# A change to a kernel

A Trainium2 kernel in raw Bass. Each change is traced through the code before it is run; then its result is given, and at the end why.

## The inputs

From the reference program:

~~~python
D_MODEL = 1024
BATCH = 1
SEQ = 128
DEPTH = 2
DEC_BATCH = 1
DEC_SEQ = 256
PAST_LEN = 128
GRID_W = 64
N_BRANCH = 4
BRANCH_W = D_MODEL // 4
HEAD_DIM = 64
Q_BLOCK = 128
NA_HEADS = BRANCH_W // HEAD_DIM
NA_WIN_R = 8
NA_WIN_C = 16
SWA_HEADS = BRANCH_W // HEAD_DIM
SWA_KV_HEADS = SWA_HEADS // 2
SWA_WINDOW = 128
SWA_BLOCK = 128
HY_WIDTH = BRANCH_W
HY_ORDER = 2
HY_FREQS = 16
HY_EMB = 1 + 2 * HY_FREQS
HY_HIDDEN = 64
HY_MIN_DECAY = 3.07
HY_MAX_DECAY = 15.35
DIFF_HD = 32
DIFF_HEADS = BRANCH_W // (2 * DIFF_HD)
D_FF = 128 * ((8 * D_MODEL // 3 + 127) // 128)
ROPE_BASE = 10000.0
EPS = 1e-6
NEG = -1e30
N_MOD = 9
NA_W = 3 * NA_HEADS * HEAD_DIM
SWA_QW = SWA_HEADS * HEAD_DIM
SWA_KVW = SWA_KV_HEADS * HEAD_DIM
SWA_W = SWA_QW + 2 * SWA_KVW
HY_IN_W = 3 * HY_WIDTH
DIFF_W = 3 * DIFF_HEADS * 2 * DIFF_HD
GATE_W = N_BRANCH * D_MODEL
SPLIT_IDX = (NA_W, NA_W + SWA_W, NA_W + SWA_W + HY_IN_W, NA_W + SWA_W + HY_IN_W + DIFF_W)
IN_W = SPLIT_IDX[-1] + GATE_W
~~~

The reference program's inputs, by name, type and shape:

~~~text
x_prompt: float32 [1, 128, 1024]
x_sample: float32 [1, 256, 1024]
cache_na_k: float32 [1, 2, 4, 128, 64]
cache_na_v: float32 [1, 2, 4, 128, 64]
cache_swa_k: float32 [1, 2, 2, 128, 64]
cache_swa_v: float32 [1, 2, 2, 128, 64]
cache_diff_k: float32 [1, 2, 4, 128, 64]
cache_diff_v: float32 [1, 2, 4, 128, 64]
c: float32 [1, 1024]
c_ctx: float32 [1024]
w_ada: float32 [2, 1024, 9216]
b_ada: float32 [2, 9216]
norm_ffn1: float32 [2, 1024]
norm_mix: float32 [2, 1024]
norm_ffn2: float32 [2, 1024]
final_norm: float32 [1024]
ffn1_w1: float32 [2, 1024, 2816]
ffn1_w3: float32 [2, 1024, 2816]
ffn1_w2: float32 [2, 2816, 1024]
ffn2_w1: float32 [2, 1024, 2816]
ffn2_w3: float32 [2, 1024, 2816]
ffn2_w2: float32 [2, 2816, 1024]
w_in: float32 [2, 1024, 6912]
w_branch: float32 [2, 4, 256, 1024]
w_out: float32 [2, 1024, 1024]
na_rpb: float32 [2, 4, 15, 31]
swa_sink: float32 [2, 4]
hy_short_w: float32 [2, 3, 768]
hy_short_b: float32 [2, 768]
hy_w1: float32 [2, 33, 64]
hy_b1: float32 [2, 64]
hy_w2: float32 [2, 64, 64]
hy_b2: float32 [2, 64]
hy_w3: float32 [2, 64, 1024]
hy_sin_freq: float32 [2, 64]
hy_log_decay: float32 [2, 1024]
hy_skip: float32 [2, 2, 256]
diff_lambda: float32 [2, 4, 32]
diff_subln: float32 [2, 64]
~~~

## The kernel

This version passes the check below. Parts that the changes do not touch are left out, as marked.

~~~python
import math
from contextlib import ExitStack
import numpy as np
import concourse.bass as bass
from concourse import mybir
F32 = mybir.dt.float32
F32R = mybir.dt.float32r
ALU = mybir.AluOpType
ACT = mybir.ActivationFunctionType
AX_X = mybir.AxisListType.X
D, T_CTX, T_DEN, DEPTH, PAST = 1024, 128, 256, 2, 128
GRID_W, WIN_R, WIN_C = 64, 8, 16
D_FF = 2816
P = 128
T = T_CTX + T_DEN
TB = T // P
# ... lines 17 to 21 left out
HY_FREQS, HY_EMB, HY_HID = 16, 33, 64
GROUPS = ((0, T_CTX), (T_CTX, T))
# ... lines 24 to 28 left out
FILTER_TILES = 15
NA_EARLY = 1
LAGS = (0, 0, 2, 6)
THIRDS = (8, 8, 6)
SH1, SC1, G1, SH2, SC2, G2, SH3, SC3, G3 = range(N_MOD)
# ... lines 34 to 45 stand in the diff
K_NTN = K_SP + P
K_TM = K_NTN + 3
K_COLS = K_TM + 3
K_LATE = K_COLS
K_ALL = K_LATE + 1024
# ... lines 51 to 54 left out
V_SHORT = V_FIN + C
V_SKIP = V_SHORT + DEPTH * 24
V_MLP = V_SKIP + DEPTH * 4
# ... lines 58 to 66 left out
    def __init__(self, kind, n0, tiles, l=0, which=0, hp=0, ffn=0, q=0, third=0, iters=0, first=False):
        self.kind, self.n0, self.tiles, self.l, self.which, self.hp = kind, n0, tiles, l, which, hp
        self.ffn, self.q, self.third, self.iters, self.first = ffn, q, third, iters, first
def phases():
    out, n = [], 0
    def add(kind, tiles=0, **more):
# ... lines 73 to 114 left out
    for n0 in MIX_N0:
# ... lines 116 to 119 left out
def parts(tiles):
    return [(*t, part) for t in tiles for part in range(PARTS)]
def paced(tiles, side):
    out = []
    scale = len(tiles) / sum(x for x in side if not isinstance(x, tuple))
    at, done = 0.0, 0
    for x in side:
        if isinstance(x, tuple):
            out.append(x)
            continue
        at += x * scale
        upto = min(len(tiles), int(at + 0.5))
        out += tiles[done:upto]
        done = upto
    return out + tiles[done:]
def attention_steps(*kinds):
    units = [(kind, w) for kind in kinds for w in range(6)]
    out, waiting, turned = [], None, None
# ... lines 138 to 141 left out
    for kind, w in units:
        if turned is not None:
            values(turned)
            turned = None
        if waiting is not None:
            out.append(("turn", *waiting))
            turned, waiting = waiting, None
            if kind == DF:
                out.append(1.2)
                values(turned)
                turned = None
        out.append(("scores", kind, w))
        if kind == DF:
# ... lines 155 to 163 left out
            turned = (kind, w)
# ... lines 165 to 191 left out
        tile = s[0] in ("proj", "fused", "out")
# ... lines 193 to 211 left out
def mix_plan():
    fil = [0.5, ("sinmlp", 0), 8.0, ("sinmlp", 1), 5.5]
    for o in range(2):
        for tk in range(TB):
            if (3 * o + tk) % 2 == 0:
                fil.append(("pair", (3 * o + tk) // 2))
            fil += [("taps", o, tk), 2.6, ("tapadd", o, tk), 0.8, ("tapsum", o, tk), 0.2]
        fil += [("scale", o), 3.0, ("filter", o, 0), ("filter", o, 1), 1.6, ("filter", o, 2), 0.8]
    proj = [("proj", k) for k in range(N_PROJ)]
# ... lines 221 to 227 stand in the diff
            rest.append(s)
            if turns and s[0] == "scores":
                rest.append(turns.pop(0))
        elif turns and rest[-1][0] == "probs":
            rest += [s / 2, turns.pop(0), s / 2]
        else:
# ... lines 234 to 249 stand in the diff
    out = [parts([("out", c)]) for c in range(C)]
    plan += out[0][:PARTS - 1] + out[1][:1] + out[0][PARTS - 1:] + out[1][1:] + [("xsquare", 0)]
    for c in range(2, C):
        plan += out[c] + [("xsquare", c - 1)]
    return staged(plan)
def build(nc, w_main, w_fused, w_ada, c_rep, consts, vecs, lam, x_in, rope, bias, logdecay, kctx, vctx, mlp_w, mlp_w3, zt, dft,
          y_out, nk, nv):
    ctx = ExitStack()
    with ctx:
        def sb(name, shape, dt=F32):
            return ctx.enter_context(nc.sbuf_tensor(name, shape, dt))
        def sem(name):
            return ctx.enter_context(nc.semaphore(name))
# ... lines 263 to 266 left out
        kk = sb("kk", [P, K_COLS])
        vv = sb("vv", [P, V_COLS])
        mod = sb("mod", [P, N_MOD * C, 2])
        coef = sb("coef", [P, 3, C, 2])
        modb = sb("modb", [P, 2, C, 2])
        kt = sb("kt", [P, 5, 512])
        q_swa = sb("q_swa", [P, 2, T])
        vt = sb("vt", [P, 4, 640])
        areaM, areaE, areaF = sb("areaM", [P, 3072]), sb("areaE", [P, 3072]), sb("areaF", [P, 3072])
        pr = sb("pr", [P, 2, T])
        prT = sb("prT", [P, T + 2])
        diag = prT[:, 0:T].rearrange("p (b t) -> p b t", b=TB)
        rstd_row, rstd_one = prT[:, 0:T], prT[:, 0:T + 2]
        with nc.sbuf_tensor("o_hi", [P, 2, 2, T], F32R) as o_hi, nc.sbuf_tensor("o_lo", [P, 2, 2, T], F32R) as o_lo:
# ... lines 281 to 286 stand in the diff
        hy = areaG[:, 0:7 * T].rearrange("p (j t) -> p j t", t=T)
        q_df = areaG[:, 7 * T:9 * T].rearrange("p (j t) -> p j t", t=T)
        q_na = areaG[:, 9 * T:11 * T].rearrange("p (j t) -> p j t", t=T)
        v_all = areaG[:, 11 * T:16 * T].rearrange("p (j t) -> p j t", t=T)
        k_tok = areaG[:, 11 * T:11 * T + 640].rearrange("p (j t) -> p j t", t=P)
        ths = (q_na, q_na, q_na, areaE[:, 0:2 * T].rearrange("p (j t) -> p j t", t=T))
        late = areaG[:, 11 * T:11 * T + 1024]
        gateds = (None, v_all[:, 3:5, :], v_all[:, 3:5, :], areaE[:, 2 * T:4 * T].rearrange("p (j t) -> p j t", t=T))
        h_f = areaM[:, :].rearrange("p (c t) -> p c t", t=T)
# ... lines 296 to 301 stand in the diff
        spec = areaE[:, 768:2304].rearrange("p (f s c) -> p f s c", f=TB, s=2)
        spec_t = areaE[:, 2304:2816].rearrange("p (s c) -> p s c", s=2)
        sub_n, sub_o = areaE[:, 2304:2304 + T], areaE[:, 2304 + T:2304 + 2 * T]
        sq = areaF[:, :].rearrange("p (c t) -> p c t", t=T)
# ... lines 306 to 328 left out
        ident = kk[:, K_ID:K_ID + P]
        ones = kk[:, K_ONES:K_ONES + P]
        eps = kk[:, K_EPS:K_EPS + 1]
        bank0, bank1, ps_br, ps_o = (ctx.enter_context(nc.psum_tensor(n, [P, 512], F32)) for n in ("bank0", "bank1", "ps_br", "ps_o"))
        ps_att = ctx.enter_context(nc.psum_tensor("ps_att", [P, 4, 512], F32))
        banks = [bank0, bank1, ps_att[:, 0, :], ps_att[:, 1, :]]
        ps_s, ps_t = ps_att[:, 2, :], ps_att[:, 3, :]
# ... lines 336 to 340 left out
        vecs_in, xn_ready = sem("vecs_in"), sem("xn_ready")
        taps_h, spec_prod, half_ready = sem("taps_h"), sem("spec_prod"), sem("half_ready")
        consts_in, raw_in = sem("consts_in"), [sem(f"raw_in{i}") for i in range(RING)]
        hi_ready, lo_ready, tile_done, drained = sem("hi_ready"), sem("lo_ready"), sem("tile_done"), sem("drained")
        cond_act, rows_in, rows_act = sem("cond_act"), sem("rows_in"), sem("rows_act")
        head_in = [sem(f"head_in{i}") for i in range(HEAD_SLOTS)]
        pad_zero, head_used, head_row = sem("pad_zero"), sem("head_used"), sem("head_row")
        pick_ready, head_done, head_mod, head_coef = sem("pick_ready"), sem("head_done"), sem("head_mod"), sem("head_coef")
        sq_sum = sem("sq_sum")
        coef_ready, raw_hi, raw_lo, raw_used = sem("coef_ready"), sem("raw_hi"), sem("raw_lo"), sem("raw_used")
        g_hi_ready, row_ready, late_in = sem("g_hi_ready"), sem("row_ready"), sem("late_in")
        ada_in, ada_done = [sem(f"ada_in{i}") for i in range(ADA_SLOTS)], sem("ada_done")
        silu_done, gf_ready, g_lo_ready = sem("silu_done"), sem("gf_ready"), sem("g_lo_ready")
        sq_ready, ss_ready, rms_ready = sem("sq_ready"), sem("ss_ready"), sem("rms_ready")
        diag_ready, rstd_ready = sem("diag_ready"), sem("rstd_ready")
        h_ready, h_hi_ready, h_lo_ready = sem("h_ready"), sem("h_hi_ready"), sem("h_lo_ready")
        dve_order, act_order = sem("dve_order"), sem("act_order")
        lam_exp, lam_dot = sem("lam_exp"), sem("lam_dot")
        mlp_in, tables_in = sem("mlp_in"), sem("tables_in")
        filt_in, ctx_in, bias_ready = sem("filt_in"), sem("ctx_in"), sem("bias_ready")
        mlp_mm, mlp_arg, mlp_sin = sem("mlp_mm"), sem("mlp_arg"), sem("mlp_sin")
        taps_mm, win_ready, taps_ready, abs_ready, sum_mm = (sem("taps_mm"), sem("win_ready"), sem("taps_ready"),
                                                             sem("abs_ready"), sem("sum_mm"))
        scale_ready, filt_mm, filt_ready = sem("scale_ready"), sem("filt_mm"), sem("filt_ready")
        t_ready, t_free = sem("t_ready"), sem("t_free")
        rot_ready, rope_done = sem("rot_ready"), sem("rope_done")
        vk_ready, vk_free, sink_ready = sem("vk_ready"), sem("vk_free"), sem("sink_ready")
        scores_ready, max_ready, exp_done, probs_ready = (
            sem("scores_ready"), sem("max_ready"), sem("exp_done"), sem("probs_ready"))
        values_done, o_hi_ready, o_lo_ready = sem("values_done"), sem("o_hi_ready"), sem("o_lo_ready")
# ... lines 371 to 376 stand in the diff
        T_PER = len(t_index)
        U_PER = 18
        def pair_no(l, ty, w):
            return U_PER * l + 6 * ty + w
# ... lines 381 to 383 left out
        def turns_before(step):
            done = [t_index[s] + 1 for s in plan[:plan.index(step)] if s in t_index]
# ... lines 386 to 394 left out
        tiles = {("proj", k): k for k in range(RAW_TILES)}
        for step in plan:
            if step[0] in ("proj", "fused", "out"):
                tiles.setdefault(step[:-1], len(tiles))
        def tile_of(step):
# ... lines 400 to 405 stand in the diff
            return FB * p.q + sum(THIRDS[:p.third])
        def vcol(i):
            return vv[:, i:i + 1]
        block = ctx.enter_context(nc.Block())
        group_of = {m0 + k: g for g, (_, m0, count) in enumerate(ADA_GROUPS) for k in range(count)}
# ... lines 411 to 414 left out
        def _(sp):
            def load(base, src):
# ... lines 417 to 419 left out
                sp.dma_start(raw[:, slot, 0:width(base)], src).then_inc(raw_in[slot], 16)
# ... lines 421 to 441 left out
            sp.dma_start(kk[:, 0:K_EARLY], consts[:, 0:K_EARLY]).then_inc(consts_in, 16)
# ... lines 443 to 451 left out
            for n in range(3, N_TILES):
# ... lines 453 to 462 left out
                if n == RING:
                    sp.dma_start(kk[:, K_EARLY:K_COLS], consts[:, K_EARLY:K_COLS]).then_inc(tables_in, 16)
# ... lines 465 to 471 left out
        def _(act):
            order = [0]
            def link(ins):
                order[0] += 1
                ins.then_inc(act_order, 1)
                act.wait_ge(act_order, order[0])
# ... lines 478 to 491 left out
            def x_square(c, drained_at):
                if drained_at is None:
                    act.wait_ge(consts_in, 32)
                else:
                    act.wait_ge(drained, drained_at)
# ... lines 497 to 503 left out
            def raw_norm(p):
# ... lines 505 to 509 left out
                act.activation(rstd_row, ps_o[:, 0:T], ACT.Sqrt, bias=eps, scale=1.0 / D).then_inc(rms_ready, 1)
# ... lines 511 to 554 left out
            def up(p):
                def high(i):
                    if p.q:
                        act.wait_ge(gf_ready, fcount(p) + i - FB + 1)
                    else:
                        act.wait_ge(drained, p.n0 + 2 * i + 2)
                    act.activation(g_hi[:, i, :], gf[:, i % 2, 0:T], ACT.Copy).then_inc(g_hi_ready, 1)
                for j in range(p.tiles):
# ... lines 563 to 565 left out
                    if p.q == 0 and j % 2 == 0:
# ... lines 567 to 569 left out
                        if fcount(p) + i >= 2:
                            act.wait_ge(drained, n - 2)
                        act.activation(sil[:, s, 0:T], bank(n)[:, 0:T], ACT.Silu).then_inc(silu_done, 1)
                    elif p.q and j % 2:
                        act.wait_ge(drained, n)
# ... lines 575 to 595 left out
            def mix(p):
# ... lines 597 to 599 left out
                for step in plan:
# ... lines 601 to 607 left out
                    elif kind == "gate":
                        at, i, n = p.n0 + tile_of(step), step[1], step[2]
                        act.wait_ge(tile_done, at + 1)
                        act.wait_ge(drained, at - 1)
# ... lines 612 to 616 left out
                    elif kind == "sinmlp":
                        rows = slice(0, HY_HID * (step[1] + 1))
                        act.wait_ge(mlp_arg, 2 * l + step[1] + 1)
                        act.activation(fg[rows, :], q_df[rows, 0, :], ACT.Sin).then_inc(mlp_sin, 1)
                    elif kind == "taps":
                        _, o, tk = step
# ... lines 623 to 630 left out
                    elif kind == "tapsum":
                        _, o, tk = step
# ... lines 633 to 644 left out
                    elif kind == "scores":
# ... lines 646 to 648 left out
                        for hh in range(2):
# ... lines 650 to 654 left out
                            for m in range(2 if ty == DF else 1):
                                dst = pr_2 if m else pr
# ... lines 657 to 707 left out
        def _(dve):
            order = [0]
            def link(ins):
                order[0] += 1
                ins.then_inc(dve_order, 1)
                dve.wait_ge(dve_order, order[0])
# ... lines 714 to 763 left out
            def raw_norm(p):
# ... lines 765 to 778 left out
                def drain(j):
                    dst, s = proj_place(j)
# ... lines 781 to 801 left out
            def norm(p):
# ... lines 803 to 806 left out
                def reciprocal_root():
                    dve.wait_ge(rms_ready, k + 1)
                    link(dve.reciprocal(inv_rms, rms))
                    dve.tensor_tensor(diag, ident.unsqueeze(1).broadcast_to([P, TB, P]), inv_rms.unsqueeze(2).broadcast_to([P, TB, P]),
                                      ALU.mult).then_inc(diag_ready, 1)
                if k == 0:
                    dve.wait_ge(consts_in, 32)
                    dve.tensor_reduce(pick, ident.rearrange("p (i m) -> p m i", m=32)[:, 0:2, :], AX_X, ALU.add).then_inc(pick_ready, 1)
# ... lines 815 to 821 left out
                def scaled(c):
                    dve.tensor_tensor(sq[:, c, :], x[:, c, :], ps_o[:, 0:T], ALU.mult).then_inc(xn_ready, 1)
                if p.which == 3:
                    for c in range(C):
                        dve.scalar_tensor_tensor(h_f[:, c, :], x[:, c, :], vcol(V_FIN + c), ps_o[:, 0:T], ALU.mult, ALU.mult).then_inc(y_fin, 1)
# ... lines 827 to 830 left out
                dve.tensor_copy(mod[:, 0:ADA_FIRST, :], ps_br[:, 0:2 * ADA_FIRST].rearrange("p (a g) -> p a g", g=2)).then_inc(head_mod, 1)
# ... lines 832 to 839 left out
            def h_low(count, src, c):
                dve.wait_ge(h_hi_ready, count + 1)
                dve.tensor_tensor(g_lo[:, c, :], src, g_hi[:, c, :].bitcast(F32), ALU.subtract).then_inc(h_lo_ready, 1)
            def up(p):
                for j in range(p.tiles):
# ... lines 845 to 848 left out
                    if p.q and j % 2 == 0:
# ... lines 850 to 852 left out
                        dve.tensor_tensor(sil[:, s, :], b[:, 0:T + 2], rstd_one, ALU.mult).then_inc(drained, 1)
                        if j:
                            gate_up(p, f - 1)
                    elif p.q:
                        dve.wait_ge(tile_done, n + 1)
                        dve.wait_ge(g_lo_ready, f - 1)
                        dve.tensor_tensor(gf[:, s, :], b[:, 0:T + 2], rstd_one, ALU.mult).then_inc(drained, 1)
                    elif j % 2:
# ... lines 861 to 864 left out
                        dve.tensor_tensor(gf[:, s, 0:T], sil[:, s, 0:T], b[:, 0:T], ALU.mult).then_inc(drained, 2)
# ... lines 866 to 868 left out
            def gate_up(p, f):
# ... lines 870 to 872 left out
                dve.wait_ge(drained, p.n0 + 2 * i + 2)
# ... lines 874 to 889 left out
            def add_to_x(n, c):
# ... lines 891 to 894 left out
                last.then_inc(drained, 1)
# ... lines 896 to 935 left out
            def mix(p):
# ... lines 937 to 939 left out
                for step in plan:
# ... lines 941 to 948 left out
                    elif kind == "proj":
# ... lines 950 to 953 left out
                        dst, s = proj_place(k)
                        dve.tensor_scalar(dst, bank(p.n0 + k)[:, 0:T], s, None, ALU.mult).then_inc(drained, 1)
                    elif kind == "gate":
# ... lines 957 to 961 left out
                        if i == 0:
                            dst = merged[:, n, :]
                        else:
                            dst = gateds[i][:, n % 2, :]
                            if n >= 2 or i > 1:
                                dve.wait_ge(merged_done, a - 1)
                        dve.scalar_tensor_tensor(dst, ths[i][:, n % 2, :], 1.0, ps_br[:, 0:T], ALU.add, ALU.mult).then_inc(drained, 1)
                        if i:
                            dve.wait_ge(drained, at + 1)
                            if a:
                                dve.wait_ge(merged_done, a)
                            dve.tensor_tensor(merged[:, n, :], merged[:, n, :], dst, ALU.add).then_inc(merged_done, 1)
                    elif kind == "merged":
                        if step[1] == 0:
                            dve.wait_ge(kv_out, 16 * 6 * (l + 1))
                        if step[1] == 1:
                            dve.wait_ge(drained, p.n0 + N_PROJ + 3 * C)
# ... lines 979 to 986 left out
                    elif kind == "sinmlp":
# ... lines 988 to 991 left out
                        rows = slice(0, HY_HID * (j + 1))
# ... lines 993 to 1000 left out
                    elif kind == "taps":
                        _, o, tk = step
# ... lines 1003 to 1005 left out
                        ins = dve.tensor_tensor(win, (ps_s, ps_br)[q % 2][:, :], win, ALU.mult)
                        if tk < 2:
                            link(ins)
                            ins = dve.tensor_scalar(win[:, 256:512], win[:, 256:512], kk[:, K_TM + tk:K_TM + tk + 1], None, ALU.mult)
                        ins.then_inc(taps_h, 1)
                    elif kind == "tapadd":
                        _, o, tk = step
                        dve.wait_ge(abs_ready, 6 * l + 3 * o + tk + 1)
                        dve.tensor_tensor(hab[:, 0:256], hab[:, 0:256], hab[:, 256:512], ALU.add).then_inc(half_ready, 1)
                    elif kind == "scale":
                        o = step[1]
                        dve.wait_ge(sum_mm, 6 * l + 3 * (o + 1))
                        for g, L in enumerate((T_CTX, T_DEN)):
                            order[0] += 1
                            dve.tensor_scalar(f_inv[:, g, :], ps_t[:, 256 * g:256 * (g + 1)], EPS, float(L), ALU.add, ALU.mult).then_inc(dve_order, 1)
                        dve.wait_ge(dve_order, order[0])
                        dve.reciprocal(f_inv, f_inv).then_inc(scale_ready, 1)
                    elif kind == "filter":
                        _, o, fc = step
                        q = 6 * l + 3 * o + fc
                        dve.wait_ge(filt_mm, q + 1)
                        dve.wait_ge(scale_ready, 2 * l + o + 1)
                        g = 0 if fc == 0 else 1
                        psx = (ps_o, ps_s)[q % 2][:, :].rearrange("p (s c) -> p s c", s=2)
                        inv = f_inv[:, g:g + 1, :].broadcast_to([P, 2, 256])
# ... lines 1031 to 1045 stand in the diff
                        k0, k1 = keys(b)
                        dve.wait_ge(scores_ready, pair_no(l, ty, w) + 1)
                        for hh in range(2):
                            ps, nm = att(ty, w, hh), column(8, ty, w, hh)
                            if ty == NA and b:
                                dve.wait_ge(bias_ready, l + 1)
                                link(dve.tensor_tensor(ps[:, 0:256], ps[:, 0:256], na_bias[:, b - 1, 2 * blk + hh, :], ALU.add))
                            if ty == SWA and b:
                                c0 = 128 if b == 1 else 0
                                link(dve.tensor_tensor(ps[:, c0:c0 + P], ps[:, c0:c0 + P], kk[:, K_SWM + P * (b - 1):K_SWM + P * b], ALU.add))
                            src = ps_att[:, 2 * hh:2 * hh + 2, 0:k1 - k0] if ty == DF else ps[:, 0:k1 - k0]
                            red = dve.tensor_reduce(nm, src, AX_X, ALU.max, negate=True)
# ... lines 1058 to 1063 left out
                    elif kind == "probs":
                        _, ty, w = step
                        nk_ = keys(unit(w)[1])[1] - keys(unit(w)[1])[0]
                        for hh in range(2):
                            dve.wait_ge(exp_done, 2 * pair_no(l, ty, w) + hh + 1)
                            rs, rr, dst = column(12, ty, w, hh), column(16, ty, w, hh), pr[:, hh, 0:nk_]
# ... lines 1070 to 1078 left out
                    elif kind == "outs":
# ... lines 1080 to 1082 left out
                        dve.tensor_tensor(o_lo[:, buf(br), blk, :], ps_o[:, 0:T], o_hi[:, buf(br), blk, :].bitcast(F32), ALU.subtract).then_inc(o_lo_ready, 1)
                    elif kind == "subinv":
# ... lines 1085 to 1088 left out
                        if b == TB - 1:
                            dve.scalar_tensor_tensor(sub_n, sub_o, tiny[:, 26 + l:27 + l], sub_n, ALU.mult, ALU.mult).then_inc(onorm_ready, 1)
                    elif kind == "subout":
                        blk = step[1]
                        dve.wait_ge(o_hi_ready, 8 * l + out_pair(3, blk) + 1)
                        dve.tensor_tensor(o_lo[:, buf(3), blk, :], sub_n, o_hi[:, buf(3), blk, :].bitcast(F32), ALU.subtract).then_inc(o_lo_ready, 1)
                    elif kind == "short":
# ... lines 1096 to 1098 left out
                        dve.wait_ge(drained, p.n0 + 16 + j + 1)
# ... lines 1100 to 1104 left out
                        if j in (0, 1):
                            dve.memset(tiny[:, 28:29], 0.0).then_inc(y_ready, 1)
                    elif kind == "spectrum":
                        _, o, fc = step
                        q = 6 * l + 3 * o + fc
                        Y = (ps_s, ps_o)[q % 2][:, :].rearrange("p (s c) -> p s c", s=2)
                        Fr, Fs = (filt[:, o, fc, s:s + 1, :].broadcast_to([P, 2, 256]) for s in range(2))
# ... lines 1112 to 1115 left out
                            dve.wait_ge(spec_ready, q)
                        dve.tensor_tensor(spec[:, fc], Y, Fr, ALU.mult)
                        dve.tensor_tensor(spec_t, Y, Fs, ALU.mult).then_inc(spec_prod, 1)
                    elif kind == "conv":
# ... lines 1120 to 1133 stand in the diff
                elif p.kind == "up":
                    up(p)
                elif p.kind == "down":
                    down(p)
                    dve.wait_ge(drained, p.n0 + p.tiles)
                else:
                    mix(p)
                    dve.wait_ge(drained, p.n0 + p.tiles)
        @block.gpsimd
        def _(pool):
            def up(p):
                with pool.Fori(0, p.iters) as i:
                    for s in range(2):
# ... lines 1147 to 1149 left out
                        pool.tensor_tensor(g_lo[:, at, :].rearrange("p a t -> p (a t)"), gf[:, s, 0:T],
                                           g_hi[:, at, :].rearrange("p a t -> p (a t)").bitcast(F32), ALU.subtract).then_inc(g_lo_ready, 1)
            def norm(p):
                k = nidx(p)
                for c in range(1, C if is_raw(p) else C - 1):
# ... lines 1155 to 1157 left out
                    pool.tensor_tensor(sq[:, 0, :], sq[:, 0, :], sq[:, c, :], ALU.add).then_inc(sq_sum, 1)
# ... lines 1159 to 1167 left out
                for c in range(C):
                    pool.wait_ge(h_hi_ready, C * p.hp + c + 1)
                    pool.tensor_tensor(h_lo[:, c, 0:T], h_f[:, c, :], h_hi[:, c, 0:T].bitcast(F32), ALU.subtract).then_inc(h_lo_ready, 1)
            def layer_loads(l):
# ... lines 1172 to 1175 left out
                pool.dma_start(areaE[:, 0:2048], bias[l]).then_inc(ctx_in, 16)
                pool.dma_start(areaE[:, 2048:3072], rope).then_inc(ctx_in, 16)
                pool.dma_start(kt[:, :, T:512], kctx[l]).then_inc(ctx_in, 16)
                pool.dma_start(vt[:, 3, :], vctx[l]).then_inc(ctx_in, 16)
                pool.wait_ge(ctx_in, 64 * (l + 1))
# ... lines 1181 to 1184 left out
                pool.tensor_tensor(b8, b8, m, ALU.add).then_inc(bias_ready, 1)
            def mix(p):
# ... lines 1187 to 1189 left out
                pool.dma_start(dft_t, dft).then_inc(filt_in, 16)
                for step in plan:
                    if step[0] == "vk" and step[1] in (1, 2, 4):
                        ty = (1, 2, 4).index(step[1])
                        a, b = ((0, 2), (2, 3), (3, 5))[ty]
                        pool.wait_ge(vk_free, 5 * l + step[1] + 1)
                        src = k_tok[:, a:b, :].rearrange("p j t -> p (j t)").rearrange("p (h d) -> p h d", d=64)
                        pool.dma_start(nk[ty][l].rearrange("h s d -> s h d"), src).then_inc(kv_out, 16)
                        src = vt[:, 0, P * a:P * b].rearrange("p (h d) -> p h d", d=64)
                        pool.dma_start(nv[ty][l].rearrange("h s d -> s h d"), src).then_inc(kv_out, 16)
# ... lines 1200 to 1205 stand in the diff
                        pool.wait_ge(taps_h, q + 1)
                        if o:
# ... lines 1208 to 1213 stand in the diff
                        Z = spec[:, fc]
                        pool.wait_ge(spec_prod, q + 1)
                        pool.tensor_tensor(Z[:, 0, :], Z[:, 0, :], spec_t[:, 1, :], ALU.subtract)
                        pool.tensor_tensor(Z[:, 1, :], Z[:, 1, :], spec_t[:, 0, :], ALU.add).then_inc(spec_ready, 1)
# ... lines 1218 to 1230 left out
        def _(pe):
            def ready(base, rep=0):
                pe.wait_ge(lo_ready, base + 1 + 4 * rep)
                if LAST_IN_BANK[base] >= 0:
                    pe.wait_ge(drained, LAST_IN_BANK[base] + 1 + 4 * rep)
            def tile(base, a_hi, a_lo, chunks, cols, before=None, off=0, out=None, count=True, only=None, used=None):
                slot = base % RING
                dst = (bank(base) if out is None else out)[:, 0:cols]
# ... lines 1239 to 1274 left out
            def square_rows(p):
# ... lines 1276 to 1278 left out
                pe.matmul(ps_o[:, 256:T], ones, sq[:, 0, 256:T], start=True, stop=True).then_inc(ss_ready, 1)
            def rstd(k):
                pe.wait_ge(diag_ready, 2 if k else 1)
                pe.matmul(ps_o[:, 0:256], ones, prT[:, 0:256], start=True, stop=True)
                pe.matmul(ps_o[:, 256:T], ones, prT[:, 256:T], start=True, stop=True).then_inc(rstd_ready, 1)
# ... lines 1284 to 1336 left out
            def down(p):
# ... lines 1338 to 1342 left out
                early, late = range(k - 2), range(k - 2, k)
# ... lines 1344 to 1351 left out
            def mix(p):
                l = p.l
                def have(k):
                    pe.wait_ge(drained, p.n0 + k + 1)
# ... lines 1356 to 1358 left out
                for step in plan:
# ... lines 1360 to 1362 left out
                    if kind in ("proj", "out"):
                        before = None
                        if step[:2] in (("proj", RAW_TILES), ("out", 0)):
                            hp = 2 * l + (1 if kind == "proj" else 2)
                            def before(c, hp=hp):
                                pe.wait_ge(h_lo_ready, C * hp + c + 1)
                        a_hi, a_lo = (h_hi, h_lo) if kind == "proj" else (g_hi, g_lo)
                        tile(p.n0 + tile_of(step), a_hi, a_lo, C, T, before, only=part_of(step))
                    elif kind == "fused":
                        _, i, n, part = step
                        at = p.n0 + tile_of(step)
                        tile(at, h_hi, h_lo, C, T, count=False, only=part_of(step))
                        if part < PARTS - 1:
                            continue
                        br = BRANCH_ORDER[i]
# ... lines 1378 to 1384 stand in the diff
                        if j == 0:
                            pe.wait_ge(mlp_in, 16 * 4 * (l + 1))
                            pe.matmul(ps_s[0:HY_HID, 0:T], fw1, z_t, start=True, stop=True).then_inc(mlp_mm, 1)
                        else:
                            pe.wait_ge(mlp_sin, 2 * l + 1)
                            pe.matmul(ps_s[:, 0:T], fw2, fg[0:HY_HID, :], start=True, stop=True).then_inc(mlp_mm, 1)
                    elif kind == "pair":
# ... lines 1392 to 1399 left out
                        if l:
                            pe.wait_ge(drained, p.n0)
                        for r in range(2):
                            o, tk = divmod(2 * k + r, 3)
                            rows = slice(HY_HID * r, HY_HID * (r + 1))
                            last = pe.matmul((ps_s, ps_br)[r][:, :], fg[rows, P * tk:P * (tk + 1)], fw3[rows, 512 * o:512 * (o + 1)], start=True, stop=True)
                        last.then_inc(taps_mm, 1)
                    elif kind == "tapsum":
                        _, o, tk = step
# ... lines 1409 to 1413 left out
                        pe.matmul(ps_t[:, 256 * g:256 * (g + 1)], ones, hab[:, 0:256], start=tk < 2, stop=tk != 1).then_inc(sum_mm, 1)
                    elif kind == "filter":
                        _, o, fc = step
# ... lines 1417 to 1421 left out
                        dst = (ps_o, ps_s)[q % 2]
                        for s in range(2):
                            if fc == 0:
                                last = pe.matmul(dst[:, 256 * s:256 * (s + 1)], dft_t[:, P * s:P * (s + 1)], taps[:, 0, s, :], start=True, stop=True)
                            else:
                                for tk in range(2):
                                    a = 256 + 512 * s + 256 * tk + P * (fc - 1)
                                    last = pe.matmul(dst[:, 256 * s:256 * (s + 1)], dft_t[:, a:a + P], taps[:, 1 + tk, s, :],
                                                     start=tk == 0, stop=tk == 1)
                        last.then_inc(filt_mm, 1)
                    elif kind == "vk":
                        j = step[1]
                        have((5, 5, 9, 15, 15)[j])
                        pe.wait_ge(vk_free, 5 * l + j)
                        pe.wait_ge(taps_ready, 6 * (l + 1))
# ... lines 1437 to 1452 stand in the diff
                        q = (q_na, q_swa, q_df)[ty]
                        kb = (blk, 2, 3 + blk)[ty]
                        if ty == NA:
                            have(5)
                            pe.wait_ge(scale_ready, 2 * (l + 1))
                        else:
                            pe.wait_ge(rope_done, 7 * (l + 1))
                        pe.wait_ge(ctx_in, 64 * (l + 1))
# ... lines 1461 to 1480 left out
                    elif kind == "values":
# ... lines 1482 to 1492 left out
                        for i, ch in enumerate(chunks):
                            for hh, src in enumerate((prT, prT_2[ty])):
                                col = (64 * (2 * blk + hh), 256 + 64 * hh, 384 + 64 * (2 * blk + hh))[ty]
                                last = pe.matmul(ps_o[64 * hh:64 * hh + 64, P * b:P * (b + 1)], vt[:, ch, col:col + 64], src[:, P * i:P * (i + 1)],
                                                 start=i == 0, stop=i == len(chunks) - 1)
                        last.then_inc(values_done, 1)
                    elif kind == "subnorm":
                        blk, t = step[1], T_PER * l + t_index[step]
                        pe.wait_ge(osq_ready, 2 * l + blk + 1)
                        pe.wait_ge(t_free, t)
                        for a in (0, 64):
                            last = pe.matmul(ps_t[a:a + 64, 0:T], ones[a:a + 64, a:a + 64], sub_n[a:a + 64, :], start=True, stop=True)
                        last.then_inc(t_ready, 1)
# ... lines 1506 to 1514 stand in the diff
                        q = 6 * l + 3 * o + fc
                        pe.wait_ge(t_free, T_PER * l + t_index[("ytok", o, 1)] + 1)
                        pe.wait_ge(exp_done, 2 * U_PER * (l + 1))
                        pe.wait_ge(late_in, 16 * (l + 1))
                        pe.wait_ge(o_lo_ready, 8 * l + 6)
                        if o:
                            pe.wait_ge(y_ready, 6 * l + 4)
                        if q >= 2:
                            pe.wait_ge(spec_ready, q - 1)
                        dst = (ps_s, ps_o)[q % 2]
                        for s in range(2):
                            if fc == 0:
# ... lines 1527 to 1535 stand in the diff
                        pe.wait_ge(spec_ready, 6 * l + 3 * (o + 1))
                        dst = (ps_s, ps_o)[blk]
# ... lines 1538 to 1548 stand in the diff
            for p in PHASES:
                if p.kind == "norm":
                    norm(p)
                elif p.kind == "up":
# ... lines 1553 to 1567 left out
    return PHASES[[q is p for q in PHASES].index(True) + 1]
def norm_before(p):
    return PHASES[[q is p for q in PHASES].index(True) - 1]
def shape_constants():
    k = np.zeros((P, K_ALL), np.float64)
# ... lines 1573 to 1587 stand in the diff
    k[:, K_NAM:K_NAM + 256] = np.where(ok, 0, NEG)
    k[:, K_SWM:K_SWM + P] = np.where(i[None, :] <= i[:, None], 0, NEG)
    k[:, K_SWM + P:K_SWM + 2 * P] = np.where(i[:, None] <= i[None, :], 0, NEG)
    def half(L, fn):
        a = np.arange(L)
        return fn(math.pi * np.outer(2 * a + 1, 2 * a + 1) / (4 * L))
    def whole(L, fn):
        a = np.arange(L)
        return fn(math.pi * np.outer(a, 2 * a + 1) / (2 * L))
# ... lines 1597 to 1609 stand in the diff
        nf = dh // 4
        f = (10000.0 ** (-np.arange(nf, dtype=np.float32) / nf)).astype(np.float32)
# ... lines 1612 to 1618 stand in the diff
        ang = (np.float32(2.0 * math.pi) * tn[:, None] * np.arange(1, HY_FREQS + 1, dtype=np.float32)[None, :]).astype(np.float64)
        z.append(np.concatenate([tn[:, None], np.cos(ang), np.sin(ang)], 1))
    z = np.concatenate(z, 0).T
    f = lambda a: np.ascontiguousarray(a, dtype=np.float32)
    return f(k), f(dft), f(rope.reshape(P, 4 * T_DEN)), f(z)
def kernel(**inp):
# ... lines 1625 to 1641 left out
    for p in PHASES:
# ... lines 1643 to 1653 left out
        elif p.kind == "mix":
# ... lines 1655 to 1661 left out
            for i, br in enumerate(BRANCH_ORDER):
# ... lines 1663 to 1665 left out
                dst = w_fused[4 * C * p.l + C * i:4 * C * p.l + C * (i + 1)]
# ... lines 1667 to 1672 left out
    consts, dft, rope, zt = shape_constants()
# ... lines 1674 to 1711 left out
    ins = [nc.dram_tensor(k, w.shape, mybir.dt.from_np(w.dtype), kind="ExternalInput").ap() for k, w in arrays.items()]
    y_out = nc.dram_tensor("y_out", (P, C * T), F32, kind="ExternalOutput").ap()
    kv = {}
    for nm, h in (("na", 4), ("swa", 2), ("diff", 4)):
        for w in "kv":
            kv[nm + w] = nc.dram_tensor(f"new_{nm}_{w}", (DEPTH, h, T_CTX, 64), F32, kind="ExternalOutput").ap()
# ... lines 1718 to 1722 left out
~~~

## The check

Each version is built for the chip and then run in the instruction-level simulator with its race detector on. The run must end, and the outputs must be finite and agree with the reference within bounds. A version can fail by a data race, a semaphore race, a deadlock, NaN or inf, wrong values, a read of memory that it has not written, or a refusal by the build. The simulator fills memory that was never written with NaN and refuses most reads of bytes that still belong to an earlier tile.

## Change 1, to the kernel above

~~~diff
--- before.py
+++ after.py
@@ -34,12 +34,12 @@
 N_PROJ = 22
 BRANCH_ORDER = (0, 1, 3, 2)
 NA, SWA, DF = range(3)
+ROPE_TILE = (6, 7, 8, 10, 11, 12, 13)
 LAM_INIT = [0.8 - 0.6 * math.exp(-0.3 * l) for l in range(DEPTH)]
 K_ID, K_ONES = 0, P
 K_EPS = 2 * P
 K_EARLY = K_EPS + 1
-K_R64, K_R32 = (K_EARLY + P * i for i in range(2))
-K_NAM = K_EARLY + 2 * P
+K_NAM = K_EARLY
 K_SWM = K_NAM + 256
 K_CP = K_SWM + 256
 K_SP = K_CP + P
@@ -221,7 +221,7 @@
     plan = paced(parts(proj[RAW_TILES:FILTER_TILES]), fil)
     na = attention_steps(NA)
     cut = na.index(("scores", NA, NA_EARLY))
-    turns = [("vk", 2), ("vk", 3), ("vk", 4)] + [("rope", j) for j in range(7)]
+    turns = [("vk", 2), ("rope", 2), ("vk", 3), ("rope", 3), ("vk", 4), ("rope", 4), ("rope", 5), ("rope", 6)]
     rest = []
     for s in na[cut:]:
         if isinstance(s, tuple):
@@ -234,16 +234,16 @@
             rest.append(s)
     for s in turns:
         rest += [s, 0.8]
-    plan += paced(parts(proj[FILTER_TILES:16]), [("vk", 0), 0.8, ("vk", 1), 0.2] + na[:cut]) + paced(parts(proj[16:]), rest)
+    plan += paced(parts(proj[FILTER_TILES:16]), [("vk", 0), 0.8, ("vk", 1), 0.2, ("rope", 0), ("rope", 1)] + na[:cut]) + paced(parts(proj[16:]), rest)
     gates = [[("fused", i, n) for n in range(C)] for i in range(4)]
     both = attention_steps(SWA, DF)
     gate_parts = parts(gates[0] + gates[1] + gates[2])
     until = len(parts(gates[0] + gates[1])) + 1
     plan += paced(gate_parts[:until], both)
-    hy = [0.4]
+    hy = [("fold", 0), ("fold", 1), 0.4]
     for o in range(2):
-        hy += [("ytok", o, 0), 1.2, ("ytok", o, 1), 1.5, ("spectrum", o, 0), ("spectrum", o, 1), 1.6, ("spectrum", o, 2), 1.8,
-               ("conv", o, 0), ("conv", o, 1), 2.8]
+        hy += [("ytok", o, 0), 1.0, ("ytok", o, 1), 1.3, ("spectrum", o, 0), ("spectrum", o, 1), 1.4, ("spectrum", o, 2), 2.6,
+               ("conv", o, 0), ("conv", o, 1), (2.8, 2.0)[o]]
     hy += [("hyout", 0), ("hyout", 1), 0.5]
     plan += paced(gate_parts[until:], hy)
     plan += parts(gates[3])
@@ -281,6 +281,7 @@
             pass
         areaO = sb("areaO", [P, 8 * T])
         tiny = sb("tiny", [P, 32])
+        folds = sb("folds", [P, 2, 2, P])
         with nc.sbuf_tensor("g_hi", [P, C, T], F32R) as g_hi, nc.sbuf_tensor("g_lo", [P, C, T], F32R) as g_lo:
             pass
         areaG = sb("areaG", [P, 2 * C * T])
@@ -296,6 +297,7 @@
         merged = h_f
         taps = areaM[:, 0:1536].rearrange("p (k s c) -> p k s c", k=TB, s=2)
         dft_t = areaM[:, 1536:1536 + 1280]
+        swapped = areaM[:, 0:7 * T_DEN].rearrange("p (j t) -> p j t", t=T_DEN)
         na_bias = areaE[:, 0:2048].rearrange("p (b h k) -> p b h k", b=2, h=4)
         rope_t = areaE[:, 2048:3072].rearrange("p (j t) -> p j t", t=T_DEN)
         y_tok = areaE[:, 0:768].rearrange("p (k c) -> p k c", k=TB)
@@ -371,6 +373,7 @@
         osq_ready, onorm_ready = sem("osq_ready"), sem("onorm_ready")
         merged_done, th_ready = sem("merged_done"), sem("th_ready")
         y_ready, spec_mm, spec_ready, conv_mm = sem("y_ready"), sem("spec_mm"), sem("spec_ready"), sem("conv_mm")
+        fold_ready = sem("fold_ready")
         out_done, kv_out, y_fin = sem("out_done"), sem("kv_out"), sem("y_fin")
         plan = mix_plan()
         t_index = {s: i for i, s in enumerate([s for s in plan if s[0] in ("turn", "subnorm", "ytok")])}
@@ -400,6 +403,12 @@
             return tiles[("fused" if step[0] == "gate" else step[0], *step[1:-1])]
         def unit(w):
             return w // 3, w % 3
+        def rope_of(j):
+            return (q_swa[:, 0], q_swa[:, 1], kt[:, 2], q_df[:, 0], q_df[:, 1], kt[:, 3], kt[:, 4])[j][:, T_CTX:T]
+        def fold(engine, blk):
+            y, back = hy[:, blk, P:2 * P], hy[:, blk, T - 1:2 * P - 1:-1]
+            engine.tensor_tensor(folds[:, blk, 0, :], y, back, ALU.add)
+            return engine.tensor_tensor(folds[:, blk, 1, :], y, back, ALU.subtract)
         def keys(b):
             return (0, 128) if b == 0 else (128, 512)
         def fcount(p):
@@ -1031,15 +1040,9 @@
                         dve.tensor_tensor(filt[:, o, fc], psx, inv, ALU.mult).then_inc(filt_ready, 1)
                     elif kind == "rope":
                         j = step[1]
-                        swa = j < 3
-                        tgt = (q_swa[:, 0], q_swa[:, 1], kt[:, 2], q_df[:, 0], q_df[:, 1], kt[:, 3], kt[:, 4])[j][:, T_CTX:T]
-                        cos, sin = (rope_t[:, 0], rope_t[:, 1]) if swa else (rope_t[:, 2], rope_t[:, 3])
-                        dve.wait_ge(rot_ready, 7 * l + j + 1)
-                        order[0] += 1
-                        dve.tensor_tensor(spare, ps_br[:, 0:T_DEN], sin, ALU.mult).then_inc(dve_order, 1)
-                        link(dve.tensor_tensor(tgt, tgt, cos, ALU.mult))
-                        dve.tensor_tensor(tgt, tgt, spare, ALU.add).then_inc(rope_done, 1)
-                        dve.wait_ge(rope_done, 7 * l + j + 1)
+                        half = 16 if j < 3 else 8
+                        dve.wait_ge(drained, p.n0 + ROPE_TILE[j] + 1)
+                        dve.stream_shuffle(swapped[:, j, :], rope_of(j), [i ^ half for i in range(32)]).then_inc(rot_ready, 1)
                     elif kind == "scores":
                         _, ty, w = step
                         blk, b = unit(w)
@@ -1120,14 +1123,24 @@
                         _, o, blk = step
                         y, gate = hy[:, blk, :], hy[:, 2 + 2 * o + blk, :]
                         dve.wait_ge(conv_mm, 4 * l + 2 * o + blk + 1)
-                        link(dve.scalar_tensor_tensor(y, y, vcol(V_SKIP + 4 * l + 2 * o + blk), (ps_s, ps_o)[blk][:, 0:T], ALU.mult, ALU.add))
-                        dve.tensor_tensor(y, y, gate, ALU.mult).then_inc(y_ready, 1)
+                        skip, ps = vcol(V_SKIP + 4 * l + 2 * o + blk), (ps_s, ps_o)[blk]
+                        order[0] += 1
+                        dve.scalar_tensor_tensor(y[:, 0:2 * P], y[:, 0:2 * P], skip, ps[:, 0:2 * P], ALU.mult, ALU.add).then_inc(dve_order, 1)
+                        link(dve.scalar_tensor_tensor(y[:, 2 * P:T], y[:, 2 * P:T], skip, ps[:, 2 * P - 1:P - 1:-1], ALU.mult, ALU.add))
+                        order[0] += 1
+                        dve.tensor_tensor(y[:, P:2 * P], y[:, P:2 * P], ps[:, 2 * P:T], ALU.add).then_inc(dve_order, 1)
+                        link(dve.tensor_tensor(y[:, 2 * P:T], y[:, 2 * P:T], ps[:, T - 1:2 * P - 1:-1], ALU.subtract))
+                        ins = dve.tensor_tensor(y, y, gate, ALU.mult)
+                        if o == 0:
+                            link(ins)
+                            fold(dve, blk).then_inc(y_ready, 1)
+                        else:
+                            ins.then_inc(y_ready, 1)
                         dve.wait_ge(y_ready, 6 * l + 2 + 2 * o + blk + 1)
                     elif kind == "hyout":
                         blk = step[1]
                         dve.wait_ge(o_hi_ready, 8 * l + out_pair(2, blk) + 1)
                         dve.tensor_tensor(o_lo[:, buf(2), blk, :], hy[:, blk, :], o_hi[:, buf(2), blk, :].bitcast(F32), ALU.subtract).then_inc(o_lo_ready, 1)
-            spare = areaM[:, 2816:3072]
             for p in PHASES:
                 if p.kind == "norm":
                     norm(p)
@@ -1200,6 +1213,15 @@
                     elif step[:2] == ("gate", 0) and step[2] == 0:
                         pool.wait_ge(kv_out, 16 * 6 * (l + 1))
                         pool.dma_start(late, consts[:, K_LATE:K_ALL]).then_inc(late_in, 16)
+                    elif step[0] == "rope":
+                        j = step[1]
+                        tgt, turned = rope_of(j), swapped[:, j, :]
+                        cos, sin = (rope_t[:, 0], rope_t[:, 1]) if j < 3 else (rope_t[:, 2], rope_t[:, 3])
+                        pool.wait_ge(ctx_in, 64 * (l + 1))
+                        pool.wait_ge(rot_ready, 7 * l + j + 1)
+                        pool.tensor_tensor(turned, turned, sin, ALU.mult)
+                        pool.tensor_tensor(tgt, tgt, cos, ALU.mult)
+                        pool.tensor_tensor(tgt, tgt, turned, ALU.add).then_inc(rope_done, 1)
                     elif step[0] == "taps":
                         _, o, tk = step
                         q = 6 * l + 3 * o + tk
@@ -1208,6 +1230,9 @@
                             pool.wait_ge(filt_mm, 6 * l + 3)
                         pool.tensor_tensor(taps[:, tk, 0, :], win[:, 0:256], win[:, 256:512], ALU.add)
                         pool.tensor_tensor(taps[:, tk, 1, :], win[:, 0:256], win[:, 256:512], ALU.subtract).then_inc(taps_ready, 1)
+                    elif step[0] == "fold":
+                        pool.wait_ge(y_ready, 6 * l + step[1] + 1)
+                        fold(pool, step[1]).then_inc(fold_ready, 1)
                     elif step[0] == "spectrum":
                         _, o, fc = step
                         q = 6 * l + 3 * o + fc
@@ -1378,7 +1403,7 @@
                         pe.wait_ge(o_lo_ready, 8 * l + 2 * i + 2)
                         pe.wait_ge(drained, at)
                         if i == 0 and n == 0:
-                            pe.wait_ge(rope_done, 7 * (l + 1))
+                            pe.wait_ge(vk_free, 5 * (l + 1))
                         tile(at, o_hi[:, buf(br)], o_lo[:, buf(br)], 2, T, off=D, out=ps_br)
                     elif kind == "sinmlp":
                         j = step[1]
@@ -1437,16 +1462,6 @@
                         for tk in range(TB):
                             pe.transpose(ps_br[:, P * tk:P * (tk + 1)], v_all[:, j, P * tk:P * (tk + 1)], ident)
                         pe.transpose(ps_br[:, 3 * P:4 * P], kt[:, j, 0:P], ident).then_inc(vk_ready, 1)
-                    elif kind == "rope":
-                        j = step[1]
-                        src = (q_swa[:, 0], q_swa[:, 1], kt[:, 2], q_df[:, 0], q_df[:, 1], kt[:, 3], kt[:, 4])[j][:, T_CTX:T]
-                        have(15)
-                        pe.wait_ge(ctx_in, 64 * (l + 1))
-                        pe.wait_ge(vk_free, 5 * (l + 1))
-                        if j:
-                            pe.wait_ge(rope_done, 7 * l + j)
-                        r = kk[:, K_R64:K_R64 + P] if j < 3 else kk[:, K_R32:K_R32 + P]
-                        pe.matmul(ps_br[:, 0:T_DEN], r, src, start=True, stop=True).then_inc(rot_ready, 1)
                     elif kind == "scores":
                         _, ty, w = step
                         blk, b = unit(w)
@@ -1506,9 +1521,12 @@
                     elif kind == "ytok":
                         _, o, blk = step
                         pe.wait_ge(y_ready, 6 * l + 2 * o + blk + 1)
+                        if o == 0:
+                            pe.wait_ge(fold_ready, 2 * l + blk + 1)
                         pe.wait_ge(t_free, T_PER * l + t_index[step])
                         for tk in range(TB):
-                            last = pe.transpose(ps_t[:, P * tk:P * (tk + 1)], hy[:, blk, P * tk:P * (tk + 1)], ident)
+                            src = folds[:, blk, tk - 1, :] if tk else hy[:, blk, 0:P]
+                            last = pe.transpose(ps_t[:, P * tk:P * (tk + 1)], src, ident)
                         last.then_inc(t_ready, 1)
                     elif kind == "spectrum":
                         _, o, fc = step
@@ -1527,9 +1545,8 @@
                                 a = (K_CP, K_SP)[s]
                                 last = pe.matmul(dst[:, 256 * s:256 * (s + 1)], kk[:, a:a + P], y_tok[:, 0, :], start=True, stop=True)
                             else:
-                                for tk in range(2):
-                                    a = 512 * s + 256 * tk + P * (fc - 1)
-                                    last = pe.matmul(dst[:, 256 * s:256 * (s + 1)], late[:, a:a + P], y_tok[:, 1 + tk, :], start=tk == 0, stop=tk == 1)
+                                a = 256 * s + P * (fc - 1)
+                                last = pe.matmul(dst[:, 256 * s:256 * (s + 1)], late[:, a:a + P], y_tok[:, 1 + s, :], start=True, stop=True)
                         last.then_inc(spec_mm, 1)
                     elif kind == "conv":
                         _, o, blk = step
@@ -1538,11 +1555,11 @@
                         for s in range(2):
                             a = (K_CP, K_SP)[s]
                             pe.matmul(dst[:, 0:T_CTX], spec[:, 0, s, P * blk:P * (blk + 1)], kk[:, a:a + P], start=s == 0, stop=s == 1)
-                        for fc in range(2):
-                            for s in range(2):
-                                a = 512 * s + 256 * fc
-                                last = pe.matmul(dst[:, T_CTX:T], spec[:, 1 + fc, s, P * blk:P * (blk + 1)], late[:, a:a + T_DEN],
-                                                 start=fc + s == 0, stop=fc + s == 2)
+                        for s in range(2):
+                            for fc in range(2):
+                                a = 512 + 256 * s + P * fc
+                                last = pe.matmul(dst[:, P * (1 + s):P * (2 + s)], spec[:, 1 + fc, s, P * blk:P * (blk + 1)], late[:, a:a + P],
+                                                 start=fc == 0, stop=fc == 1)
                         last.then_inc(conv_mm, 1)
             pe.wait_ge(vecs_in, 32)
             pe.wait_ge(cond_act, 1)
@@ -1573,15 +1590,6 @@
     i = np.arange(P)
     k[:, K_ID:K_ID + P] = np.eye(P)
     k[:, K_ONES:K_ONES + P] = 1
-    for col, dh in ((K_R64, 64), (K_R32, 32)):
-        nf = dh // 4
-        r = np.zeros((P, P))
-        for m in range(P):
-            if (m // nf) % 2 == 0:
-                r[m + nf, m] = -1
-            else:
-                r[m - nf, m] = 1
-        k[:, col:col + P] = r
     qc, kc = i % GRID_W, np.arange(256) % GRID_W
     c0 = np.clip(qc - WIN_C // 2, 0, GRID_W - WIN_C)
     ok = (kc[None, :] >= c0[:, None]) & (kc[None, :] < c0[:, None] + WIN_C)
@@ -1597,13 +1605,17 @@
     def rows(m):
         return m.reshape(2, P, 256).transpose(1, 0, 2).reshape(P, 512)
     k[:, K_CP:K_CP + P], k[:, K_SP:K_SP + P] = half(T_CTX, np.cos), half(T_CTX, np.sin)
-    k[:, K_LATE:K_LATE + 512], k[:, K_LATE + 512:K_ALL] = rows(half(T_DEN, np.cos)), rows(half(T_DEN, np.sin))
+    parity = np.where(np.arange(T_DEN) % 2, -1.0, 1.0)
+    for s, sign in enumerate((1, -1)):
+        fold = ((half(T_DEN, np.cos) + sign * half(T_DEN, np.sin) * parity) / math.sqrt(2))[0:P]
+        k[:, K_LATE + 256 * s:K_LATE + 256 * (s + 1)] = fold
+        k[:, K_LATE + 512 + 256 * s:K_LATE + 768 + 256 * s] = fold.T.reshape(2, P, P).transpose(1, 0, 2).reshape(P, 256)
     t = np.stack([i / T_CTX, i / T_DEN, (i + P) / T_DEN], 1)
     k[:, K_NTN:K_NTN + 3] = -t
     k[:, K_TM:K_TM + 3] = 1
     k[0, K_TM:K_TM + 2] = 0
     k[:, K_EPS] = EPS
-    dft = np.concatenate([whole(T_CTX, np.cos), whole(T_CTX, np.sin), rows(whole(T_DEN, np.cos)), rows(whole(T_DEN, np.sin))], 1)
+    dft = np.concatenate([whole(T_CTX, np.cos), whole(T_CTX, np.sin), rows(whole(T_DEN, np.cos)), rows(-parity * whole(T_DEN, np.sin))], 1)
     tok = np.arange(T_DEN)
     rope = np.zeros((P, 4, T_DEN))
     for j, dh in ((0, 64), (2, 32)):
@@ -1612,7 +1624,7 @@
         for m in range(P):
             pos = (tok // GRID_W if (m % dh) < dh // 2 else tok % GRID_W).astype(np.float32)
             ang = (pos * f[m % nf]).astype(np.float32).astype(np.float64)
-            rope[m, j], rope[m, j + 1] = np.cos(ang), np.sin(ang)
+            rope[m, j], rope[m, j + 1] = np.cos(ang), np.sin(ang) * (-1 if m // nf % 2 == 0 else 1)
     z = []
     for L in (T_CTX, T_DEN):
         tn = (np.arange(L, dtype=np.float32) / L)
~~~

### Trace

1. The hunks in order.
 - `ROPE_TILE` is added, `K_R64` and `K_R32` go, and `K_NAM` moves to `K_EARLY`.
 - The plan spreads the rope steps and adds `("fold", 0)`, `("fold", 1)`.
 - `folds` [P,2,2,128] is new, and `swapped` views `areaM[:, 0:1792]`.
 - `fold_ready`, `rope_of` and `fold` are new.
 - DVE rope becomes a `stream_shuffle`. DVE conv becomes five or more ops with reversed reads of `ps_s`/`ps_o`.
 - Pool gets rope and fold steps. PE fused waits on `vk_free`, PE rope goes, and ytok, spectrum and conv use folded tables.
 - Host tables `late`, `dft` and `rope` change.

2. Shuffle and sign. With nf=16 (j<3) the removed matrix gave row m, for even `m // nf`, minus the value at m+16, and otherwise plus the value at m-16. `i ^ 16` inside 32 partitions is that partner: m=0 takes 16, m=16 takes 0, m=40 takes 56. For nf=8, `i ^ 8` does the same. The sign now sits in `np.sin(ang) * (-1 if m // nf % 2 == 0 else 1)`. The mask is its own inverse, so its direction does not matter.

3. When does DVE rope read its target? `dve.wait_ge(drained, p.n0 + ROPE_TILE[j] + 1)` covers tiles 6, 7, 8, 10 to 13. Steps `("rope", 0)` and `("rope", 1)` stand beside `proj[FILTER_TILES:16]`, which is tile 15 alone, so tiles 0 to 14 are planned earlier and DVE does not wait for a drain that it issues much later. Later ropes come later still. `staged` is left out, but it is unchanged.

4. Does `swapped` overwrite live data? `taps` is `areaM[0:1536]` and `dft_t` 1536:2816; j=0 takes 0:256, j=3 768:1024, j=6 1536:1792. All filter steps lie in `fil`, planned with tiles before 15. DVE passes `dve.wait_ge(filt_mm, q + 1)` up to q=6l+5 before rope 0, so PE has finished reading both views. Aliases in lines 306 to 328 (`pr_2`, `prT_2`) are not printed and cannot be decided here.

5. `merged` is also `areaM`, and DVE gate (0,0) writes 0:384 there. PE used to wait for `rope_done` at that tile, and now waits `vk_free, 5 * (l + 1)`. Could DVE overwrite `swapped` while Pool reads it? The chunk is `paced(gate_parts[:until], both)`. The first item of `both` is the tuple `("scores", SWA, 0)`, which `paced` emits before any gate part. PE scores with ty != NA waits `rope_done, 7 * (l + 1)`. PE therefore reaches fused (0,0) only after all seven Pool ropes, and the DVE gate consumes that tile's result. The old wait is replaced by one that stands earlier in PE's stream.

6. Removed PE rope waits. `vk_free` protected `ps_br` from the vk transposes; the new fused wait holds that. `ctx_in` moves to Pool and is still in scores. `have(15)` covered rope sources, which `ROPE_TILE` now covers through `rot_ready` and `rope_done`. The context columns 0:128 of the same tiles are written by the same drains. `K_R64` and `K_R32` have no printed reader left.

7. Pool rope: `turned *= sin`, `tgt *= cos`, `tgt += turned`, with no wait between them. Is this a read-after-write race? All three operands cover 128 partitions with the same mapping. The Trainium skill's GPSIMD page says core k serves partitions 16k..16k+15 of every instruction and starts N+1 when it finishes its share of N; the stale read described there needs a different core as writer. Here no core reads another's partitions. The page's warning does not cover this case, yet it gives no explicit visibility promise, and `sq_sum` is incremented for each c in Pool's norm with lines left out. Some risk remains.

8. Pool's other order. Against DVE, `tgt` is read by the shuffle before `rot_ready`, so Pool's write is ordered. `rope_t` (areaE 2048:3072) is later overwritten by `spec`, `sub_n`, `sub_o` and `spec_t`, all downstream of scores that waited `rope_done`. Per-layer counts are 7 for both semaphores. Pool's neighbouring vk steps wait on `vk_free`, which does not depend on Pool's rope, so no cycle appears.

9. Fold, o=0. Pool waits `y_ready` 6l+1 and 6l+2, writes `folds`, then increments. PE ytok waits `fold_ready` 2l+blk+1, and at l=1, blk=1 this is 4, the total of two layers. The two fold ops are independent, like the taps pair, and Pool's in-order per-core work lets the last increment stand for both on each core's share. DVE overwrites `folds` in conv o=0 after `conv_mm`, issued after ytok on PE, whose matmuls complete in program order. Every slice of `folds` is written before its transpose.

10. Fold, o=1. DVE links `y * gate`, then writes both folds and increments `y_ready`: 2 from short, 2 from conv 0, 2 from conv 1, 6 per layer. PE waits 6l+3 and 6l+4 for o=1. Layer 1 Pool folds follow layer 0's last `conv_mm` through DVE's order.

11. DVE conv. The first two ops write disjoint halves of `y` (0:256 and 256:384), and the link waits for both counts. The next pair writes 128:256 and 256:384 and is linked again before the gate multiply. Each has one PSUM tensor input; the skip is a pointer scalar in SBUF. Reversed slices `2P-1:P-1:-1` give 255..128, and `T-1:2P-1:-1` gives 383..256, both 128 wide and in bounds. The reversed step is a free-dimension element step, so dim 0 still carries the partitions.

12. Algebra, L=256, t'=255-t, p=(-1)^f. The angle becomes (2f+1)π/2 minus itself, so cos turns into p·sin and sin into p·cos. Hence (Xc + pXs)/√2 = Σ(y+y')(cos+p·sin)/√2, and the minus case uses y-y'. These are the two `late` blocks with `folds` 0 and 1, read as `y_tok[1 + s]`. The change of basis is a reflection, which reverses the rotation, so the filter's sine needs -p: `rows(-parity * whole(...))` has it along columns f.

13. Inverse. A from s=0 goes to `dst[128:256]`, B from s=1 to `dst[256:384]`. y(t)=A+B and y(255-t)=A-B. At i=0, y[256] takes ps[255]-ps[383], which is t=127 mirrored to 128. `fold.T.reshape(2,P,P).transpose(1,0,2)` puts frequency block fc at columns 128·fc, and `a = 512 + 256*s + P*fc` reads it: 512, 640, 768, 896.

14. PSUM. In conv, each column group closes before the next `start` clears bits in the bank, and clearing keeps data, as the PSUM page states. Spectrum's halves are single matmuls. SBUF grows by 2048 bytes for `folds` and loses 1024 in `kk`.

15. Weighing: no printed line fails on every schedule. The riskiest access is Pool's unwaited chain on `turned` and `tgt`, closed by equal partitions per core in order; next is `merged` over `swapped`, closed by `rope_done` in the first SWA scores. The forecast is a pass, with a data race as the likeliest alternative.

Verdict before the run: it passes the check (chance of passing: 70 in 100).

### Result

The version failed with a data race.

~~~text
RaceCondition: Single-core race (core 0)
READ(q_swa) without proper synchronization with prior op WRITE(q_swa) which is Pool instruction #83, but this READ is only synchronized with Pool instructions through #79.
Prior Instruction I-8880 :  PL TensorTensor out=[dt.float32@q_swa_set+128:[[768, 128], [1, 256]]] in=[dt.float32@q_swa_set+128:[[768, 128], [1, 256]], dt.float32@areaE_set+2048:[[3072, 128], [1, 256]]] op=AluOpType.mult 
Current Instruction I-8881 :  PL TensorTensor out=[dt.float32@q_swa_set+128:[[768, 128], [1, 256]]] in=[dt.float32@q_swa_set+128:[[768, 128], [1, 256]], dt.float32@areaM_set:[[3072, 128], [1, 256]]] op=AluOpType.add  update:S[rope_done]++1
~~~

## Trying a fix

The message stops at `("rope", 0)`: its region is `q_swa[:, 0, 128:384]`, and `areaM` from 0 is `swapped[:, 0]`. I-8880, Pool instruction #83, writes `tgt` in `tgt * cos`. I-8881, the add, reads it while ordered only behind Pool #79. The change's Pool rope branch issues both products and the add with no wait on either product. Step 7 excused this by equal partitions, but for this check a consumer on Pool needs its producer's completion even when both are on that one engine. The add also reads `turned`, written by the first product, so one repair must cover both. An increment on the second product, waited for before the add, does: each core works in order. The printed Pool pairs in taps, fold and spectrum touch disjoint outputs and need nothing. DVE conv links its dependent ops.

~~~diff
--- before.py
+++ after.py
@@ -374,5 +374,5 @@
         merged_done, th_ready = sem("merged_done"), sem("th_ready")
         y_ready, spec_mm, spec_ready, conv_mm = sem("y_ready"), sem("spec_mm"), sem("spec_ready"), sem("conv_mm")
-        fold_ready = sem("fold_ready")
+        fold_ready, rope_mul = sem("fold_ready"), sem("rope_mul")
         out_done, kv_out, y_fin = sem("out_done"), sem("kv_out"), sem("y_fin")
         plan = mix_plan()
@@ -1221,5 +1221,6 @@
                         pool.wait_ge(rot_ready, 7 * l + j + 1)
                         pool.tensor_tensor(turned, turned, sin, ALU.mult)
-                        pool.tensor_tensor(tgt, tgt, cos, ALU.mult)
+                        pool.tensor_tensor(tgt, tgt, cos, ALU.mult).then_inc(rope_mul, 1)
+                        pool.wait_ge(rope_mul, 7 * l + j + 1)
                         pool.tensor_tensor(tgt, tgt, turned, ALU.add).then_inc(rope_done, 1)
                     elif step[0] == "taps":
~~~

The add now starts after both products have completed. `rope_mul` rises once per rope step, seven per layer in the order j = 0 to 6, so `7 * l + j + 1` is exact in both layers and waits only on an increment already issued. No tile space is added, only one semaphore. The remaining risk is a second fault that the stop at rope 0 hid: fold ordering, aliases of `areaM` in left-out lines, or the folded tables' values. Chance of passing: 84 in 100.

The patched version passed the check.

The pass confirms that the wait orders the add for the check; the patched version was not run on a chip. The patch cures the fault: both products have completed when the add starts. It keeps rope on Pool and all the rest of the change, and gives up only the overlap between the products' tail on slower cores and the add on faster ones. No other printed place needs mending.

## Why change 1 failed

The rule that decides the case: a read after a write needs the producer's completion, and for this check queue order on Pool does not give it. The message bears that out.

Before the change DVE did this work: `link(dve.tensor_tensor(tgt, tgt, cos, ALU.mult))` waited on `dve_order`, with `spare` in the count.

Harm on a chip is unclear: the Trainium skill's GPSIMD page describes stale reads across different cores, and here each core reads its own share.

The trace in hindsight. Step 7 met the right pair and set it aside because "no core reads another's partitions". That holds, but it does not give the completion that the check asks for. The step noted a risk, and the forecast stayed a pass. It was assumed that each core's in-order work stands in for a completion wait.

The diff showed otherwise. The removed DVE lines had `order[0] += 1`, `.then_inc(dve_order, 1)` and `link(...)` around the same arithmetic, and the new Pool lines have nothing in their place. Step 6 listed three of the four waits lost with the PE block (it left out `pe.wait_ge(rope_done, 7 * l + j)`, which did no harm here), but no step listed those lost with the DVE block.

The printed Pool pairs without a wait, in `taps`, `spectrum` and `fold`, have no read of the pair's first output, so they lend no support. The increment of `sq_sum` on each dependent add, named in step 7, is what a wait between those adds would need, but any such wait stands in lines left out, so the remark decides nothing.

Step 15 ranked the chain as riskiest and called it closed by equal partitions, repeating the error. Step 12 gives a loose reason: the change of basis has determinant -p, so it is a reflection for even f and a rotation for odd f, and a reflection at every f would call for a factor of -1. Its conclusion, -p for the filter's sine, holds.

To carry over. When dependent elementwise work moves from DVE to Pool, list each wait and `link` in the removed block and find its successor, or the reason why none is needed; a Pool instruction that reads what an earlier Pool instruction wrote needs a completion wait or an explicit drain for this check, even on the same partitions.
